# A change to a kernel

A Trainium2 kernel in raw Bass. Each change is traced through the code before it is run; then its result is given, and at the end why.

## The inputs

From the reference program:

~~~python
D_MODEL = 1024
BATCH = 1
SEQ = 512
DEPTH = 2
HGRN_HEADS = 4
HGRN_KEY = 128
HGRN_VAL = 128
HGRN_KW = HGRN_HEADS * HGRN_KEY
HGRN_VW = HGRN_HEADS * HGRN_VAL
HGRN_CHUNK = 64
POOL_WINDOWS = (2, 4, 8, 16)
POOL_GROUP = 128
POOL_WIDTH = POOL_GROUP * len(POOL_WINDOWS)
FOX_HEADS = 16
FOX_HEAD_DIM = 64
FOX_WIDTH = FOX_HEADS * FOX_HEAD_DIM
FOX_BLOCK = 128
EVEN_IN = 2 * HGRN_KW + 2 * HGRN_VW + 2 * POOL_WIDTH
EVEN_MIX = HGRN_VW + POOL_WIDTH
ODD_IN = 4 * FOX_WIDTH + FOX_HEADS
N_EVEN = (DEPTH + 1) // 2
N_ODD = DEPTH // 2
EPS = 1e-6
N_MIXERS = 3
CHUNK = 64
D_FF = 2816
LN_EPS = 1e-5
NORM_EPS = 1e-6
DN_ALPHA = (2 * DEPTH) ** 0.25
DN_BETA = (8 * DEPTH) ** -0.25
GLA_HEADS = 4
GLA_DK = D_MODEL // (2 * GLA_HEADS)
GLA_DV = D_MODEL // GLA_HEADS
GLA_KEY = GLA_HEADS * GLA_DK
GLA_VAL = GLA_HEADS * GLA_DV
GLA_RANK = 16
GLA_TAU = 16.0
GLA_SPLITS = (GLA_KEY, GLA_KEY, GLA_VAL, GLA_VAL, GLA_RANK)
RET_HEADS = 4
RET_DK = D_MODEL // RET_HEADS
ROPE_BASE = 10000.0
def setup_inputs(seed=0):
    out = dict(first_inputs(seed))
    for name, value in second_inputs(seed + 1).items():
        if name != "x":
            out[name + "_2"] = value
    return out
def setup_inputs(seed=0):
    import zlib
    import numpy as np
    out = dict(_drawn_inputs(seed))
    spreads = {}
    factors = {'hgrn_lb': 6.727,
     'hgrn_onorm_g': 6.816,
     'pool_scale': 7.462,
     'fox_qnorm_g': 8.0,
     'fox_knorm_g': 8.0,
     'gla_b_gate_2': 6.227,
     'gla_norm_g_2': 8.0,
     'ret_norm_g_2': 8.0}
    for name, (base, spread) in spreads.items():
        noise = np.random.default_rng([zlib.crc32(name.encode()), seed]).standard_normal(out[name].shape)
        drawn = base * np.exp(spread * noise) if base else spread * noise
        out[name] = __import__('jax').numpy.asarray(drawn.astype(out[name].dtype))
    for name, factor in factors.items():
        out[name] = (out[name] * factor).astype(out[name].dtype)
    return out
~~~

## The kernel

This version passes the check below. Parts that the changes do not touch are left out, as marked.

~~~python
from collections import defaultdict
from contextlib import ExitStack, contextmanager
import numpy as np
import concourse.bass as bass
from concourse import mybir
F32 = mybir.dt.float32
F32R = mybir.dt.float32r
I32 = mybir.dt.int32
ALU = mybir.AluOpType
ACT = mybir.ActivationFunctionType
AX = mybir.AxisListType.X
P = 128
T = 512
NT = T // P
D = 1024
KD = D // P
# ... lines 17 to 19 left out
NH = 4
# ... lines 21 to 24 left out
ALPHA = 4.0 ** 0.25
NEG = -1e30
CREDIT = 512
LEVELS = (1, 2, 4, 8, 16, 32, 64)
def _columns():
    at, out = 0, {}
# ... lines 31 to 60 left out
    rope = np.stack([np.cos(ang), np.sin(ang)], axis=1).astype(np.float32)
# ... lines 62 to 67 left out
    def __init__(self, prog, value, loop):
        self.prog, self.value, self.loop = prog, value, loop
class Progress:
    def __init__(self, k, name, eng, inc=1, credit=0):
        self.k, self.name, self.eng, self.inc = k, name, eng, inc
        self.sem = k.sem("s_" + name)
        self.n = credit
        self.seen = {}
        k.progs.append(self)
    def wait(self, *tokens):
        for t in tokens:
            if isinstance(t, str):
                self.k.wait_noted(self, t)
            elif isinstance(t, (list, tuple)):
                self.wait(*t)
            elif t is not None:
                self.k.wait_token(self, t)
class Kernel:
    def __init__(self, nc, ctx, counts):
        self.nc, self.ctx, self.counts = nc, ctx, counts
        self.loop, self.progs, self.noted, self.found = None, [], {}, {}
    def sem(self, name):
        return self.ctx.enter_context(self.nc.semaphore(name))
    def wait_token(self, me, t):
        L = self.loop
        if L is not None and t.loop is L:
            key = (t.prog.name, L.name)
            if me.seen.get(key, -1) < t.value:
                me.seen[key] = t.value
# ... lines 97 to 105 stand in the diff
        if L is None or (got and got[0].loop is L):
            for t in got:
# ... lines 108 to 114 stand in the diff
                continue
            key = (prog, L.name, "last")
            if me.seen.get(key, -1) < off:
                me.seen[key] = off
# ... lines 119 to 142 stand in the diff
            yield i
            self.loop = None
        L.end()
        self.weights.end_loop(n, pieces)
class Loop:
    def __init__(self, k, name, n, pieces):
        self.k, self.name, self.n, self.pieces = k, name, n, pieces
        known = k.counts.get(name)
        self.dry = known is None
# ... lines 152 to 158 stand in the diff
        per = {p.name: p.n - self.start[p.name] for p in self.k.progs}
        last = {a: [(t.prog.name, t.value - self.start[t.prog.name]) for t in b]
# ... lines 161 to 167 stand in the diff
class Weights:
    def __init__(self, k, raw, hi, lo):
        self.k, self.raw, self.hi, self.lo = k, raw, hi, lo
        self.loaded = [k.sem(f"s_loaded{s}") for s in range(SLOTS)]
        self.rounded = [k.sem(f"s_rounded{s}") for s in range(SLOTS)]
        self.split = [k.sem(f"s_split{s}") for s in range(SLOTS)]
        for s in range(SLOTS):
            k.nc.vector.sem_inc(self.split[s], 1)
        self.n = {what: [0] * SLOTS for what in ("load", "convert", "use")}
    def number(self, what, s, k=1, plus=0):
        L, n = self.k.loop, self.n[what][s]
# ... lines 179 to 185 left out
    def load(self, s, halves):
# ... lines 187 to 189 left out
        for dst, src in halves:
            sp.dma_start(dst, src).then_inc(self.loaded[s], 16)
    def convert(self, s, gate=None):
# ... lines 193 to 196 left out
        else:
            nc.gpsimd.wait_ge(self.loaded[s], self.number("convert", s, k=32))
            po = k.prog("pool")
            po.wait("gate")
            raw = self.raw[:, s, :].rearrange("p (c n) -> p c n", n=D)
            ins = nc.gpsimd.tensor_tensor(raw, raw, gate.unsqueeze(1).broadcast_to((P, 2, D)), ALU.mult)
            ins.then_inc(po.sem, 1)
            po.n += 1
            k.prog("act").wait(Token(po, po.n, k.loop))
        k.prog("act").wait(f"used{s}")
        nc.scalar.activation(self.hi[:, s, :], self.raw[:, s, :], ACT.Copy).then_inc(self.rounded[s], 1)
# ... lines 208 to 212 left out
        self.k.nc.tensor.wait_ge(self.split[s], self.number("use", s, plus=1))
# ... lines 214 to 218 left out
def emit(nc, ctx, k, a):
    def sb(name, shape, dt=F32, c=ctx):
        return c.enter_context(nc.sbuf_tensor(name, shape, dt))
    psum = ctx.enter_context(nc.psum_tensor("psum", [P, 8, T], F32))
    bank = [psum[:, b, :] for b in range(8)]
    acc = sb("acc", [P, NT, D])
    h_hi, h_lo = sb("h_hi", [P, KD, T], F32R), sb("h_lo", [P, KD, T], F32R)
    w_raw = sb("w_raw", [P, SLOTS, PIECE])
    w_hi, w_lo = sb("w_hi", [P, SLOTS, PIECE], F32R), sb("w_lo", [P, SLOTS, PIECE], F32R)
    oh_hi, oh_lo = sb("oh_hi", [P, 2, T], F32R), sb("oh_lo", [P, 2, T], F32R)
# ... lines 229 to 237 stand in the diff
        return consts[:, at + lo:at + lo + (size - lo if n is None else n)]
    ident, ones = const("ident"), const("ones")
    PE = Progress(k, "pe", nc.tensor, credit=CREDIT)
    SC = Progress(k, "act", nc.scalar, credit=CREDIT)
    VE = Progress(k, "dve", nc.vector, credit=CREDIT)
    PO = Progress(k, "pool", nc.gpsimd, credit=CREDIT)
    SP = Progress(k, "sp", nc.sync)
    for e in (PE, SC, VE, PO):
        e.eng.sem_inc(e.sem, CREDIT)
    W = k.weights = Weights(k, w_raw, w_hi, w_lo)
    def do(e, ins, note=None):
        ins.then_inc(e.sem, e.inc)
        e.n += e.inc
        t = Token(e, e.n, k.loop)
        if note:
            k.noted[note] = [t]
        return t
    def note(name, *tokens):
        k.noted[name] = [t for t in tokens if t is not None]
    queues = {}
    def dma(name, out, in_, eng=None):
        if name not in queues:
            queues[name] = Progress(k, "dma_" + name, eng or nc.gpsimd, inc=16)
        q = queues[name]
        return do(q, q.eng.dma_start(out, in_))
    def act(out, in_, func, *waits, **kw):
        SC.wait(*waits)
        return do(SC, nc.scalar.activation(out, in_, func, **kw))
    def tt(out, x, y, op, *waits, e=VE):
        e.wait(*waits)
        return do(e, e.eng.tensor_tensor(out, x, y, op))
    def ts(out, x, s1, s2, op0, op1, *waits, e=VE):
        e.wait(*waits)
        if s2 is None:
            return do(e, e.eng.tensor_scalar(out, x, s1, None, op0))
        return do(e, e.eng.tensor_scalar(out, x, s1, s2, op0, op1))
    def stt(out, x, s, y, op0, op1, *waits):
        VE.wait(*waits)
        return do(VE, nc.vector.scalar_tensor_tensor(out, x, s, y, op0, op1))
    def recip(out, x, *waits):
        VE.wait(*waits)
        return do(VE, nc.vector.reciprocal(out, x))
    def enter_scratch():
        for e in (SC, VE, PO, PE):
            e.wait("scratch")
    def wait_apart(*tokens):
        VE.wait(*tokens, "spare")
        do(VE, nc.vector.memset(spare[:], 0.0), "spare")
    mult, add, sub = ALU.mult, ALU.add, ALU.subtract
# ... lines 287 to 290 left out
    def project(s, c, b, last=True):
        PE.wait(f"bank{b}", "h7")
        for kk in range(KD):
# ... lines 294 to 299 left out
    def project_steps(s, b0, b1):
        PE.wait(f"bank{b0}", f"bank{b1}")
        for kk in range(KD):
            PE.wait(f"h{kk}")
# ... lines 304 to 309 left out
        done = do(PE, ins, f"used{s}")
# ... lines 311 to 316 left out
    def project_tokens(s, banks, c0=0, n=256, last=True):
        per = T // n
        done = []
        for t in range(NT):
            b = banks[t // per]
            if t % per == 0:
                PE.wait(f"bank{b}", "h7")
            o = bank[b][:, (t % per) * n:(t % per + 1) * n]
            for kk in range(KD):
# ... lines 326 to 329 left out
                ins = nc.tensor.matmul(o, h_hi[:, kk, x], w_lo[:, s, w], start=False, stop=kk == KD - 1)
            if t == NT - 1 and last:
                done.append(do(PE, ins, f"used{s}"))
            elif t % per == per - 1:
                done.append(do(PE, ins))
        return done
    def split_oh(c, value, *waits, hi=oh_hi, lo=oh_lo, free="oh"):
# ... lines 337 to 343 stand in the diff
            b = 4 + j % 4
            x, w = slice(t * P, (t + 1) * P), slice(c * D + n * T, c * D + (n + 1) * T)
            nc.tensor.matmul(bank[b][:], hi[:, c, x], w_hi[:, s, w], start=first, stop=False)
            nc.tensor.matmul(bank[b][:], lo[:, c, x], w_hi[:, s, w], start=False, stop=False)
            return nc.tensor.matmul(bank[b][:], hi[:, c, x], w_lo[:, s, w], start=False, stop=last)
        def evacuate(j, done):
            t, n = outs[j]
            b = 4 + j % 4
            dst = acc[:, t, n * T:(n + 1) * T]
            e = stt(dst, bank[b][:], scale, dst, mult, add, done, "acc")
            note(f"bank{b}", e)
            return e
        PE.wait(ready[0])
        for j in range(4):
            PE.wait(f"bank{4 + j}")
            part(j, order[0], True, False)
        PE.wait(ready[1])
        last = None
        for j in range(8):
            if j >= 4:
                PE.wait(f"bank{4 + j % 4}")
                part(j, order[0], True, False)
            ins = part(j, order[1], False, True)
            if j == 7:
                done = do(PE, ins, f"used{s}")
                note(free, done)
# ... lines 370 to 376 stand in the diff
        v = m.rearrange("(k p) n -> p k n", p=P)
        W.load(s, [(wview(s)[:, :, c * P:(c + 1) * P], v[:, :, bass.ds(cols[c], P)]) for c in range(2)])
    def load_wide(s, m, col):
# ... lines 380 to 383 left out
    def sigmoid_part(tmp, x, *waits):
        t = act(tmp, x, ACT.Exp, *waits, scale=-1.0)
# ... lines 386 to 388 left out
    t_x = dma("x", acc[:], a["x"].rearrange("b (t p) d -> p (b t) d", p=P))
    k.noted["acc"] = [t_x]
    vrow = val[:, 0, 0:2 * P].rearrange("p (g n) -> p g n", n=P)
    po_t = do(PO, nc.gpsimd.memset(vrow, 0.0))
# ... lines 393 to 398 stand in the diff
    vec, at = {}, 0
    PO.wait(po_t)
    for name, src, n in (
# ... lines 402 to 410 left out
        vec[name] = at
        at += n
    for name, src in (("qnorm", a["fox_qnorm_g"]), ("knorm", a["fox_knorm_g"])):
        for half in range(2):
            t_v = dma("vec", vrow[at:at + 1, 0, half * DH:(half + 1) * DH], src)
        vec[name] = at
# ... lines 417 to 425 left out
    SC.wait(t_tr)
    t_vc = act(vcol[:].rearrange("p g n -> p (g n)"), bank[0][:, 0:2 * P], ACT.Copy)
    note("bank0", t_vc)
    def vc(name, j, n=1, g=0):
        return vcol[:, g, bass.ds(vec[name] + j, n)]
# ... lines 431 to 443 left out
    cond = sb("cond", [P, 8])
    sg = sb("sg", [P, 8])
    t = sigmoid_part(sg[:], vc("c", 0, 8))
    t_cond = tt(cond[:], vc("c", 0, 8), sg[:], mult, t)
    mod = sb("mod", [P, 2, 24])
    first = ctx.enter_context(ExitStack())
# ... lines 450 to 456 stand in the diff
        PE.wait(f"bank{b}", t_cond)
        for j in range(6):
            r, n = j % AR, base + j // AR + 1
            SP.wait(f"ada{r}")
            nc.sync.dma_start(ada_raw[:, r, :].rearrange("p (k n) -> p k n", n=P),
                              w[:, :, bass.ds(i * 768 + j * P, P)]).then_inc(ada_loaded[r], 16)
            nc.tensor.wait_ge(ada_loaded[r], i * 32 + 16 * n)
            for kk in range(KD):
                ins = nc.tensor.matmul(bank[b][:, j:j + 1], ada_raw[:, r, kk * P:(kk + 1) * P],
                                       cond[:, kk:kk + 1], start=kk == 0, stop=kk == KD - 1)
            t = do(PE, ins, f"ada{r}")
        t = tt(mod[:, l, bass.ds(i * 6, 6)], bank[b][:, 0:6], vc("ada_b", l * 24 + i * 6, 6), add, t)
# ... lines 469 to 522 stand in the diff
        t3 = ts(ex[:, 2, :], ex[:, 1, :], edge[:, 1:2], None, mult, None, t2)
        PE.wait(t3, f"bank{b0}", f"bank{b1}")
        for n, (b, o, j, rhs) in enumerate(((b0, 0, 0, q0[:, P:2 * P]), (b0, 1, 0, ex[:, 0, :]), (b0, 2, 0, ex[:, 2, :]),
# ... lines 526 to 536 left out
    def diag_scores(kk, qq, b, *waits):
        PE.wait(f"bank{b}", *waits)
# ... lines 539 to 550 left out
    def masked_diag(ST, mask, kk, qq, b, *waits):
        t = diag_scores(kk, qq, b, *waits)
        return t, keep_diag(ST, mask, b, t)
    def head_values(b, v, c, ST, *waits):
        PE.wait(f"bank{b}", *waits)
        for j in range(NT):
            ins = nc.tensor.matmul(bank[b][:, j * P:T], v[:, j, c * P:(c + 1) * P],
# ... lines 558 to 560 left out
        return x.rearrange("p (j n) -> p j n", n=n)
    with ExitStack() as c2:
# ... lines 563 to 576 stand in the diff
        do(PO, nc.gpsimd.memset(ST[:], 0.0))
        do(PO, nc.gpsimd.memset(s_qs[:], 0.0))
# ... lines 579 to 585 stand in the diff
            PO.wait("e_pw")
            t_pw = dma("pool_w", s_pw[:], a["pool_w"][0][bass.ds(i, 1)].rearrange("g c d -> (g c) d"))
# ... lines 588 to 598 left out
            VE.wait(t)
# ... lines 600 to 633 left out
            ready = level_operands(0)
            td = diag_scores(s_key[:], s_q[:], 6, t_key, t_q)
            next(steps)
            for n in range(len(LEVELS)):
# ... lines 638 to 642 left out
                ready = after
                next(steps)
            u = keep_diag(ST[:], const("level", (len(LEVELS) - 1) * P, P), 6 + len(LEVELS) % 2, td)
# ... lines 646 to 652 stand in the diff
            t = act(s_u[:, 0, 16:16 + T], bank[0][:], ACT.Copy, tu, "e_u")
            t_u = act(s_E[:, 0, :], bank[0][:], ACT.Copy, "e_E0")
            note("bank0", t_u)
            nc.scalar.preload_act_table_set("natural_log_exp_and_others")
            VE.wait(t_u)
            for n in range(4):
                sh = 2 ** n
                src, dst = s_u[:, n % 2, :], s_u[:, (n + 1) % 2, :]
# ... lines 661 to 672 left out
            r1 = split_oh(1, s_gb, t)
            note("e_qs0", r1)
            tp = head_values(2, s_v[:], 0, ST[:], u, t_v, t_cr)
# ... lines 676 to 679 left out
            t = do(PE, nc.tensor.matmul(bank[3][:], ones, s_sq, start=True, stop=True))
            t = act(s_rs, bank[3][:], ACT.Ln, t, scale=1.0 / P, bias=eps[:, 0:1])
            note("bank3", t)
# ... lines 683 to 700 stand in the diff
        hi, lo = sb(name + "_hi", [P, KD, P], F32R, ctx2), sb(name + "_lo", [P, KD, P], F32R, ctx2)
        t0 = dma(name, raw[:], m.rearrange("(k p) n -> p k n", p=P)[:, :, col:col + 16])
        t1 = do(PO, nc.gpsimd.memset(hi[:].bitcast(F32), 0.0))
        t2 = do(PO, nc.gpsimd.memset(lo[:].bitcast(F32), 0.0))
        t3 = act(hi[:, :, 0:16], raw[:], ACT.Copy, t0, t2)
        t4 = tt(lo[:, :, 0:16], raw[:], hi[:, :, 0:16].bitcast(F32), sub, t3)
        PE.wait(t4, "h7", f"bank{b}")
        for kk in range(KD):
            ins = three(bank[b][:], hi[:, kk, :], lo[:, kk, :], h_hi[:, kk, :], h_lo[:, kk, :],
                        kk == 0, kk == KD - 1)
        return do(PE, ins)
    def log_sigmoid(out, tmp, xb, *waits):
        t = act(tmp, xb, ACT.Abs, *waits)
# ... lines 714 to 724 stand in the diff
        with ExitStack() as c3:
            t = narrow(odd_w, 4096, 0, c3, "fl")
# ... lines 727 to 730 left out
            PO.wait(t)
            t1 = do(PO, nc.gpsimd.memset(tmp[:], 1.0))
            VE.wait(t1, t)
# ... lines 734 to 744 left out
        def head_norm(dst, g, src, b, *waits):
            tb = []
            for c in range(2):
                t = act(o_sq[:, c, :], bank[src + c][:], ACT.Square, waits[c], "o_S0")
# ... lines 749 to 752 left out
            for c in range(2):
                t = act(o_rs[:, c, :], bank[b + c][:], ACT.Ln, tb[c], f"o_PT{c}", scale=1.0 / DH, bias=eps[:, 0:1])
                note(f"bank{b + c}", t)
                t = act(o_rs[:, c, :], o_rs[:, c, :], ACT.Exp, t, scale=-0.5)
                t = stt(dst[:, c, :], bank[src + c][:], g, o_rs[:, c, :], mult, mult, t, "o_qk")
# ... lines 758 to 764 stand in the diff
            W.convert(1)
            for hh in range(4):
# ... lines 767 to 795 left out
            def scores(n):
# ... lines 797 to 810 left out
                VE.wait(y)
# ... lines 812 to 861 left out
            PE.wait("bank4", "bank5", ready[-1])
            for c in range(2):
# ... lines 864 to 868 left out
                if c == 0:
                    r0 = r
# ... lines 871 to 894 stand in the diff
            t = act(f_s[:, s, :], bank[2 * s][:], ACT.Silu, tg, f"f_h{s}")
            note(f"bank{2 * s}", t)
            t = tt(f_h[:, s, :], f_s[:, s, :], bank[2 * s + 1][:], mult, t, tu)
            note(f"bank{2 * s + 1}", t)
# ... lines 899 to 905 stand in the diff
            W.convert(1)
            W.convert(2)
            W.use(0)
            r0 = hidden(0)
            if more:
                W.convert(0)
# ... lines 912 to 954 stand in the diff
            enter_scratch()
            low = sb("g_low", [16, T], c=c2)
            with ExitStack() as c3:
# ... lines 958 to 960 left out
                note("scratch", t_low)
            enter_scratch()
# ... lines 963 to 979 stand in the diff
                load_rows(1, a["gla_w_out_2"][0], (i * 256, i * 256 + P))
                PO.wait("g_wg")
                t_wg = dma("w_gate", g_wg[:], a["gla_w_gate_2"][0][:, bass.ds(i * P, P)])
# ... lines 983 to 988 left out
                VE.wait(t, "g_c")
# ... lines 990 to 1036 left out
                PE.wait(t_v, *k.noted["bank5"], *k.noted["bank4"])
# ... lines 1038 to 1042 left out
                for c in range(2):
                    PE.wait(tsq[c])
                    ins = nc.tensor.matmul(bank[0][:], ones, g_sq[:, c, :], start=c == 0, stop=c == 1)
# ... lines 1046 to 1050 left out
                for c in range(2):
# ... lines 1052 to 1054 left out
                    r.append(split_oh(c, g_r[:, c, :], u))
                note("g_x", u)
                note("g_sq", u)
# ... lines 1058 to 1095 stand in the diff
                for s in range(2):
                    load_rows(s, a["ret_w_out_2"][0], (i * 512 + s * 256, i * 512 + s * 256 + P))
                W.convert(1)
# ... lines 1099 to 1137 left out
                for q in range(NT):
                    PE.wait(f"bank{q}")
                    for j in range(q + 1):
                        ins = nc.tensor.matmul(bank[q][:], ST[:, j, (q - j) * P:(q - j + 1) * P], r_v[:, j, :],
                                               start=j == 0, stop=j == q)
                    tp = do(PE, ins)
                    VE.wait(tp)
                    t = do(VE, nc.vector.bn_stats(stat[:, q, 0:6], bank[q][:]))
                    wait_apart(t)
                    t = do(VE, nc.vector.bn_aggr(stat[:, q, 12:14], stat[:, q, 0:6]))
                    t = act(stat[:, q, 14:15], stat[:, q, 13:14], ACT.Ln, t, bias=eps[:, 0:1])
# ... lines 1149 to 1155 stand in the diff
                r = []
                for c in range(4):
                    PE.wait(f"bank{4 + c}")
# ... lines 1159 to 1164 left out
                note("r_g", x)
                W.convert(1)
                W.use(0)
# ... lines 1168 to 1189 stand in the diff
        "gla_w_out_2", "ret_w_in_2", "ret_norm_g_2", "ret_w_out_2"]
def kernel(**inputs):
    import numpy as _np
# ... lines 1193 to 1197 left out
    counts = {}
    for _ in range(2):
# ... lines 1200 to 1203 left out
        counts = build(nc, a, counts)
    r = _run(nc, [{f"in_{n}": v for n, v in arrays.items()}], core_ids=[0])
    return r.results[0]["out"]
~~~

## The check

Each version is built for the chip and then run in the instruction-level simulator with its race detector on. The run must end, and the outputs must be finite and agree with the reference within bounds. A version can fail by a data race, a semaphore race, a deadlock, NaN or inf, wrong values, a read of memory that it has not written, or a refusal by the build. The simulator fills memory that was never written with NaN and refuses most reads of bytes that still belong to an earlier tile.

## Change 1, to the kernel above

~~~diff
--- before.py
+++ after.py
@@ -97,9 +97,9 @@
                 me.eng.wait_ge(t.prog.sem, L.i * L.per(t.prog) + t.value if L.per(t.prog) else t.value)
             return
         value = t.value if t.loop is None else t.value + (t.loop.n - 1) * t.loop.per(t.prog)
-        if me.seen.get(t.prog.name, -1) < value:
-            if L is None:
-                me.seen[t.prog.name] = value
+        key = t.prog.name if L is None else (t.prog.name, L.name, "before")
+        if max(me.seen.get(t.prog.name, -1), me.seen.get(key, -1)) < value:
+            me.seen[key] = value
             me.eng.wait_ge(t.prog.sem, value)
     def wait_noted(self, me, name):
         L, got = self.loop, self.noted.get(name, [])
@@ -108,7 +108,7 @@
                 self.wait_token(me, t)
             return
         for t in got:
-            self.wait_token_before(me, t)
+            self.wait_token(me, t)
         for prog, off in L.last.get(name, []):
             p = self.prog(prog)
             if (me.seen.get((prog, L.name), -1)) >= 0:
@@ -119,24 +119,11 @@
                 value = L.start[prog] + off - L.per(p)
                 assert value > 0 or L.dry, (name, prog, value)
                 me.eng.wait_ge(p.sem, L.i * L.per(p) + max(value, 1))
-    def wait_token_before(self, me, t):
-        value = t.value if t.loop is None else t.value + (t.loop.n - 1) * t.loop.per(t.prog)
-        if me.seen.get(t.prog.name, -1) < value:
-            L = self.loop
-            if L.dry:
-                L.hoist.append((me.name, t.prog.name, value))
-            else:
-                raise AssertionError("a wait of the first round was not met before the loop")
     def prog(self, name):
         return next(p for p in self.progs if p.name == name)
     @contextmanager
     def rounds(self, name, n, pieces):
         L = Loop(self, name, n, pieces)
-        for me, prog, value in self.counts.get(name, {}).get("hoist", []):
-            m = self.prog(me)
-            if m.seen.get(prog, -1) < value:
-                m.seen[prog] = value
-                m.eng.wait_ge(self.prog(prog).sem, value)
         with self.nc.Fori(0, n) as i:
             L.i = i
             self.loop = L
@@ -152,7 +139,6 @@
         self.pers = {} if self.dry else known["per"]
         self.last = {} if self.dry else known["last"]
         self.start = defaultdict(int, {p.name: p.n for p in k.progs})
-        self.hoist = []
     def per(self, prog):
         return self.pers.get(prog.name, 0)
     def end(self):
@@ -161,7 +147,7 @@
                 for a, b in self.k.noted.items() if b and b[0].loop is self}
         if not self.dry:
             assert per == self.pers and last == self.last, self.name
-        self.k.found[self.name] = {"per": per, "last": last, "hoist": self.hoist}
+        self.k.found[self.name] = {"per": per, "last": last}
         self.pers = per
         for p in self.k.progs:
             p.n = self.start[p.name] + self.n * per[p.name]
@@ -229,9 +215,10 @@
     consts = sb("consts", [P, NCOLS])
     vcol = sb("vcol", [P, 2, P])
     eps = sb("eps", [P, 3])
+    alpha = sb("alpha", [P, 1])
     zero8, spare = sb("zero8", [P, KD]), sb("spare", [P, 1])
     col8 = sb("col8", [P, 2, KD])
-    val = sb("val", [P, 2, T])
+    val = sb("val", [P, 4, T])
     stat = sb("stat", [P, NT, 24])
     def const(name, lo=0, n=None):
         at, size = COLS[name]
@@ -337,7 +324,7 @@
         t1 = act(hi[:, c, :], value, ACT.Copy, free, *waits)
         t2 = tt(lo[:, c, :], value, hi[:, c, :].bitcast(F32), sub, t1)
         return t2
-    def out_step(s, ready, scale=1.0, order=(0, 1), hi=oh_hi, lo=oh_lo, free="oh"):
+    def out_step(s, ready, scale=1.0, order=(0, 1), hi=oh_hi, lo=oh_lo, free="oh", then=None):
         outs = [(t, n) for t in range(NT) for n in range(2)]
         def part(j, c, first, last):
             t, n = outs[j]
@@ -370,7 +357,11 @@
             else:
                 done = do(PE, ins)
             last = evacuate(j, done)
+            if then and j % 2 == 1:
+                then.tile(j // 2, last)
         note("acc", last)
+        if then:
+            then.features()
     def wview(s, n=256):
         return w_raw[:, s, :].rearrange("p (k n) -> p k n", n=n)
     def load_columns(s, m, cols):
@@ -393,6 +384,7 @@
     do(PO, nc.gpsimd.memset(eps[:, 0:1], EPS))
     do(PO, nc.gpsimd.memset(eps[:, 1:2], LN_EPS))
     do(PO, nc.gpsimd.memset(zero8[:], 0.0))
+    do(PO, nc.gpsimd.memset(alpha[:], ALPHA))
     t_eps = do(PO, nc.gpsimd.memset(eps[:, 2:3], 1.0))
     for e in (SC, VE, PE):
         e.wait(t_consts, t_eps)
@@ -450,7 +442,6 @@
     gate = sb("gate", [P, D], c=first)
     AR = 3
     ada_buf = ctx.enter_context(ExitStack())
-    ada_raw = sb("ada_raw", [P, AR, 1024], c=ada_buf)
     ada_loaded = [k.sem(f"s_ada_loaded{r}") for r in range(AR)]
     def ada_group(l, i, base, b):
         w = a["ada_w"][l].rearrange("(k p) n -> p k n", p=P)
@@ -469,54 +460,120 @@
         note(f"bank{b}", t)
         note("mod", t)
     even_w, odd_w = a["even_w_in"][0], a["odd_w_in"][0]
-    with k.rounds("ada0", 4, []) as i:
-        ada_group(0, i, 0, 7)
-    def modulated_norm(l, ctx2):
-        xn = sb(f"xn{l}", [P, NT, D], c=ctx2)
-        t = ts(col8[:, 0, :], mod[:, l, 8:16], 1.0, None, add, None, "mod", "col8")
-        t_s = tt(col8[:, 0, :], col8[:, 0, :], vc("norm_g", l * 8, 8), mult, t)
-        for j in range(KD):
-            t = ts(val[:, j % 2, 0:P], ident, mod[:, l, 16 + j:17 + j], None, mult, None,
-                   "mod", f"val{j % 2}")
-            PE.wait(t, f"bank{j // 4}")
-            tp = do(PE, nc.tensor.matmul(bank[j // 4][:, (j % 4) * P:(j % 4 + 1) * P], ones,
-                                         val[:, j % 2, 0:P], start=True, stop=True))
-            note(f"val{j % 2}", tp)
-            if j % 4 == 3:
-                t = act(gate[:, (j // 4) * T:(j // 4 + 1) * T], bank[j // 4][:], ACT.Copy, tp)
-                note(f"bank{j // 4}", t)
-        note("gate", t)
-        ssq = stat[:, :, 0]
-        for tt_ in range(NT):
-            t = act(xn[:, tt_, :], acc[:, tt_, :], ACT.Square, "acc", accum_out=stat[:, tt_, 0:1])
-        t = act(stat[:, :, 1], ssq, ACT.Ln, t, scale=1.0 / D, bias=eps[:, 0:1])
-        t = act(stat[:, :, 1], stat[:, :, 1], ACT.Exp, t, scale=-0.5)
-        for q in range(NT):
-            t = ts(xn[:, q, :], acc[:, q, :], stat[:, q, 1:2], None, mult, None, t)
-        to_features(xn, col8[:, 0, :], mod[:, l, 0:8], t, t_s)
-    def to_features(src, g, b, *waits):
-        PE.wait(*waits)
-        for j in range(8):
-            PE.wait(f"bank{j}")
+    diag4 = val[:, 3, :].rearrange("p (t n) -> p t n", n=P)
+    class Boundary:
+        def __init__(self, gain, shift, by_diag=False):
+            self.gain, self.shift, self.by_diag = gain, shift, by_diag
+            self.ready = [None] * NT
+        def tile(self, t, ready):
+            self.ready[t] = ready
+        def features(self):
+            lo4, hi4 = range(4), range(4, KD)
+            order = ((0, lo4), (1, lo4), (0, hi4), (1, hi4), (2, lo4), (2, hi4), (3, lo4), (3, hi4))
+            for t, chunks in order:
+                PE.wait(self.ready[t])
+                rhs = diag4[:, t, :] if self.by_diag else ident
+                for j in chunks:
+                    if t == 0:
+                        PE.wait(f"bank{j}")
+                    o, x = bank[j][:, t * P:(t + 1) * P], acc[:, t, j * P:(j + 1) * P]
+                    if self.by_diag:
+                        ins = nc.tensor.matmul(o, x, rhs, start=True, stop=True)
+                    else:
+                        ins = nc.tensor.transpose(o, x, rhs)
+                done = do(PE, ins)
+                if t == 3 and chunks is lo4:
+                    done4 = done
+            note("transposed", done)
+            if self.by_diag:
+                note("val3", done)
+            g, b = self.gain, self.shift
+            def parts(j):
+                d = done4 if j < 4 else done
+                x, v = bank[j][:], val[:, j % 4, :]
+                hi = act(h_hi[:, j, :], x, ACT.Identity, d, scale=g[:, j:j + 1], bias=b[:, j:j + 1])
+                if j % 2 == 1:
+                    f = act(v, x, ACT.Identity, d, f"val{j % 4}", scale=g[:, j:j + 1], bias=b[:, j:j + 1])
+                else:
+                    f = ts(v, x, g[:, j:j + 1], b[:, j:j + 1], mult, add, d, f"val{j % 4}")
+                note(f"bank{j}", hi, f)
+                return hi, f
+            made = [parts(0)]
+            for j in range(KD):
+                if j + 1 < KD:
+                    made.append(parts(j + 1))
+                hi, f = made[j]
+                t = tt(h_lo[:, j, :], val[:, j % 4, :], h_hi[:, j, :].bitcast(F32), sub, hi, f)
+                note(f"val{j % 4}", t)
+                note(f"h{j}", t)
+            self.rest()
+        def rest(self):
+            pass
+    class Modulated(Boundary):
+        def __init__(self, l):
+            t = ts(col8[:, 0, :], mod[:, l, 8:16], 1.0, None, add, None, "mod", "col8")
+            self.cols = tt(col8[:, 0, :], col8[:, 0, :], vc("norm_g", l * 8, 8), mult, t)
+            SC.wait(self.cols)
+            super().__init__(col8[:, 0, :], mod[:, l, 0:8], by_diag=True)
+        def tile(self, t, ready):
+            x = stat[:, t, 0:1]
+            r = act(val[:, 0:2, :], acc[:, t, :].rearrange("p (a b) -> p a b", a=2), ACT.Square, ready,
+                    "val0", "val1", accum_out=x)
+            note("val0", r)
+            note("val1", r)
+            r = act(x, x, ACT.Ln, r, scale=1.0 / D, bias=eps[:, 0:1])
+            r = act(x, x, ACT.Exp, r, scale=-0.5)
+            self.ready[t] = ts(diag4[:, t, :], ident, x, None, mult, None, r, "transposed")
+    def spread_gate(l):
+        v = val[:, 0:2, :].rearrange("p a (j n) -> p (a j) n", n=P)
+        t = tt(v, ident.unsqueeze(1).broadcast_to((P, KD, P)),
+               mod[:, l, 16:24].unsqueeze(2).broadcast_to((P, KD, P)), mult, "mod", "val0", "val1", "val2", "val3")
+        for c in range(2):
+            PE.wait(t, f"bank{c}")
+            tp = do(PE, nc.tensor.matmul(bank[c][:], ones, val[:, c, :], start=True, stop=True))
+            note(f"val{c}", tp)
+            t_g = act(gate[:, c * T:(c + 1) * T], bank[c][:], ACT.Copy, tp, "gate")
+            note(f"bank{c}", t_g)
+        note("gate", t_g)
+    with ExitStack() as c2:
+        NP = 3 * D // 256
+        RING = 6
+        first_w = sb("ada_first", [P, RING, KD * 256], c=c2)
+        w0 = a["ada_w"][0].rearrange("(k p) n -> p k n", p=P)
+        def fetch(n):
+            SP.wait(f"ada_free{n % RING}")
+            note(f"arrived{n}", dma(f"ada_first{n % RING}", first_w[:, n % RING, :].rearrange("p (k n) -> p k n", n=256),
+                                    w0[:, :, n * 256:(n + 1) * 256], nc.sync))
+        for n in range(RING):
+            fetch(n)
+        def first_columns(n0, n1, b):
+            PE.wait(f"bank{b}", t_cond)
+            for n in range(n0, n1):
+                PE.wait(f"arrived{n}")
+                for c in range(2):
+                    for kk in range(KD):
+                        ins = nc.tensor.matmul(bank[b][:, 2 * n + c:2 * n + c + 1],
+                                               first_w[:, n % RING, kk * 256 + c * P:kk * 256 + (c + 1) * P],
+                                               cond[:, kk:kk + 1], start=kk == 0, stop=kk == KD - 1)
+                t = do(PE, ins, f"ada_free{n % RING}")
+                if n + RING < NP:
+                    fetch(n + RING)
+            cols = slice(2 * n0, 2 * n1)
+            t = tt(mod[:, 0, cols], bank[b][:, cols], vc("ada_b", 2 * n0, 2 * (n1 - n0)), add, t)
+            note(f"bank{b}", t)
+            note("mod", t)
+            return t
+        for e in (SC, VE, PE):
+            e.wait(t_x)
+        first_columns(0, 2 * NP // 3, 7)
+        start = Modulated(0)
         for t in range(NT):
-            for j in range(KD):
-                done = do(PE, nc.tensor.transpose(bank[j][:, t * P:(t + 1) * P],
-                                                  src[:, t, j * P:(j + 1) * P], ident))
-        for j in range(KD):
-            v = val[:, j % 2, :]
-            if j % 2 == 0:
-                t = act(v, bank[j][:], ACT.Identity, done, f"val{j % 2}", scale=g[:, j:j + 1], bias=b[:, j:j + 1])
-            else:
-                t = ts(v, bank[j][:], g[:, j:j + 1], b[:, j:j + 1], mult, add, done, f"val{j % 2}")
-            note(f"bank{j}", t)
-            t = act(h_hi[:, j, :], v, ACT.Copy, t)
-            t = tt(h_lo[:, j, :], v, h_hi[:, j, :].bitcast(F32), sub, t)
-            note(f"val{j % 2}", t)
-            note(f"h{j}", t)
-        note("transposed", done)
-    with ExitStack() as c2:
-        modulated_norm(0, c2)
-    note("scratch", *k.noted["transposed"])
+            start.tile(t, None)
+        start.features()
+        first_columns(2 * NP // 3, NP, 0)
+        spread_gate(0)
+    note("scratch", *k.noted["gate"])
+    ada_raw = sb("ada_raw", [P, AR, 1024], c=ada_buf)
     def cross_tiles(q0, kend, edge, ex, ST, vw, b0, b1, *waits):
         t1 = ts(ex[:, 0, :], q0[:, 2 * P:3 * P], edge[:, 1:2], None, mult, None, *waits)
         t2 = ts(ex[:, 1, :], q0[:, 3 * P:4 * P], edge[:, 2:3], None, mult, None)
@@ -563,14 +620,14 @@
         enter_scratch()
         s_q, s_key, s_cum = (sb(n, [P, T], c=c2) for n in ("e_q", "e_key", "e_cum"))
         s_v = sb("e_v", [P, NT, P], c=c2)
-        s_ga = sb("e_ga", [P, T], c=c2)
+        s_ga, s_ex = val[:, 1, :], val[:, 0, 0:3 * P].rearrange("p (a n) -> p a n", n=P)
         s_u = sb("e_u", [P, 2, 16 + T], c=c2)
         s_d, s_E = sb("e_d", [P, 2, T], c=c2), sb("e_E", [P, 2, T], c=c2)
         s_qs, s_ks = sb("e_qs", [P, 2, T], c=c2), sb("e_ks", [P, 2, T], c=c2)
         s_q0, s_kend = sb("e_q0", [P, T], c=c2), sb("e_kend", [P, T], c=c2)
         s_gb = s_ks[:, 0, :]
         s_f = s_kend
-        s_ex, s_edge = sb("e_ex", [P, 3, P], c=c2), sb("e_edge", [P, NT], c=c2)
+        s_edge = sb("e_edge", [P, NT], c=c2)
         ST = sb("e_ST", [P, NT * 640], c=c2)
         s_sq, s_rs = s_qs[:, 1, :], s_ks[:, 1, :]
         s_pw = sb("e_pw", [P, P], c=c2)
@@ -579,7 +636,7 @@
         do(PO, nc.gpsimd.memset(s_ks[:], 0.0))
         t_z = do(PO, nc.gpsimd.memset(s_u[:], 0.0))
         SC.wait(t_z); VE.wait(t_z)
-        def even_body(i):
+        def even_body(i, then=None):
             load_columns(0, even_w, (i * P, i * P + 512))
             load_columns(1, even_w, (i * P + 1024, i * P + 1536))
             load_columns(2, even_w, (i * P + 2048, i * P + 2560))
@@ -646,7 +703,7 @@
             tu = tgb = k.noted["project"][0]
             note("e_key", td)
             note("e_q", td)
-            t_ga = act(s_ga[:], bank[3][:], ACT.Silu, tga, "e_ga")
+            t_ga = act(s_ga, bank[3][:], ACT.Silu, tga, "e_ga")
             note("bank3", t_ga)
             t_gb = act(s_gb, bank[1][:], ACT.Silu, tgb, "e_qs0")
             note("bank1", t_gb)
@@ -683,18 +740,20 @@
             t = act(s_rs, s_rs, ACT.Exp, t, scale=-0.5)
             t = stt(s_rs, bank[2][:], vc("onorm", i), s_rs, mult, mult, t)
             note("bank2", t)
-            t = tt(s_ga[:], s_ga[:], s_rs, mult, t, t_ga)
+            t = tt(s_ga, s_ga, s_rs, mult, t, t_ga)
             note("e_qs1", t)
-            r0 = split_oh(0, s_ga[:], t)
+            r0 = split_oh(0, s_ga, t)
             note("e_ga", r0)
-            ada_group(1, i, 8, 7)
+            ada_group(1, i, 0, 7)
             W.convert(0)
             W.use(1)
-            out_step(1, (r1, r0), order=(1, 0))
+            out_step(1, (r1, r0), order=(1, 0), then=then and then())
         W.convert(0)
-        with k.rounds("even", NH, [0, 1, 2, 1]) as i:
+        with k.rounds("even", NH - 1, [0, 1, 2, 1]) as i:
             even_body(i)
-    note("scratch", *k.noted["acc"])
+        even_body(NH - 1, then=lambda: Modulated(1))
+        spread_gate(1)
+    note("scratch", *k.noted["h7"], *k.noted["gate"])
     ada_buf.close()
     def narrow(m, col, b, ctx2, name):
         raw = sb(name + "_raw", [P, KD, 16], c=ctx2)
@@ -714,11 +773,6 @@
         t = act(tmp, tmp, ACT.Exp, t, scale=-1.0)
         t = act(tmp, tmp, ACT.Ln, t, bias=eps[0:tmp.shape[0], 2:3])
         return stt(out, xb, 0.0, tmp, ALU.min, sub, t)
-    with ExitStack() as c2:
-        enter_scratch()
-        modulated_norm(1, c2)
-        note("scratch", *k.noted["transposed"])
-    odd_w = a["odd_w_in"][0]
     with ExitStack() as c2:
         enter_scratch()
         cum = sb("o_cum", [FOX_H, T], c=c2)
@@ -758,7 +812,7 @@
                 note(f"bank{src + c}", t)
                 note(f"o_PT{c}", t)
             return t
-        def odd_body(i):
+        def odd_body(i, then=None):
             for s, col in ((0, 0), (1, 1024), (2, 2048), (0, 3072)):
                 load_wide(s, odd_w, i * 256 + col)
             load_rows(1, a["odd_w_out"][0], (i * 256, i * 256 + P))
@@ -871,24 +925,67 @@
             note("o_g", x)
             W.convert(0)
             W.use(1)
-            out_step(1, (r0, r))
-        with k.rounds("odd", 4, [0, 1, 2, 0, 1]) as i:
+            out_step(1, (r0, r), then=then)
+        class Plain(Boundary):
+            def rest(self):
+                PO.wait("transposed")
+                note("acc", do(PO, nc.gpsimd.tensor_tensor(
+                    acc[:], acc[:], alpha[:, 0:1].unsqueeze(2).broadcast_to((P, NT, D)), mult)))
+        with k.rounds("odd", 3, [0, 1, 2, 0, 1]) as i:
             odd_body(i)
-        note("scratch", *k.noted["acc"])
+        odd_body(3, then=Plain(const("ones"), zero8))
+        note("scratch", *k.noted["acc"], *k.noted["h7"])
     first.close()
-    enter_scratch()
-    to_features(acc, const("ones"), zero8, "acc")
-    for q in range(NT):
-        t = ts(acc[:, q, :], acc[:, q, :], ALPHA, None, mult, None, "transposed")
-    note("acc", t)
     lng, lnb = sb("lng", [P, D]), sb("lnb", [P, D])
-    def ffn(l, w, last=False):
+    class LayerNorm(Boundary):
+        def __init__(self, l, m, final=False):
+            at = (l * 3 + m) * KD
+            self.final, self.out = final, []
+            PO.wait("ln_vec")
+            dma("ln_vec", lng[:], a["ln_g_2"][l, m].partition_broadcast(P))
+            self.vec = dma("ln_vec", lnb[:], a["ln_b_2"][l, m].partition_broadcast(P))
+            super().__init__(vcol[:, 1, at:at + 8], vcol[:, 1, 48 + at:56 + at])
+        def begin(self):
+            if not self.final:
+                act(lng[:], lng[:], ACT.Copy, self.vec, scale=ALPHA)
+                self.vec = act(lnb[:], lnb[:], ACT.Copy, scale=ALPHA)
+            return self
+        def tile(self, t, ready):
+            s = stat[:, t, :]
+            VE.wait(ready)
+            for n in range(2):
+                r = do(VE, nc.vector.bn_stats(s[:, 6 * n:6 * n + 6], acc[:, t, n * T:(n + 1) * T]))
+            VE.wait(r)
+            r = do(VE, nc.vector.bn_aggr(s[:, 12:14], s[:, 0:12]))
+            mean, rstd, shift = s[:, 12:13], s[:, 14:15], s[:, 15:16]
+            r = act(rstd, s[:, 13:14], ACT.Ln, r, bias=eps[:, 1:2])
+            r = act(rstd, rstd, ACT.Exp, r, scale=-0.5)
+            if not self.final:
+                r = stt(shift, mean, -1.0, rstd, mult, mult, r)
+                self.ready[t] = act(acc[:, t, :], acc[:, t, :], ACT.Identity, r, scale=rstd, bias=shift)
+                return
+            r = stt(acc[:, t, :], acc[:, t, :], mean, lng[:], sub, mult, r, self.vec)
+            r = stt(acc[:, t, :], acc[:, t, :], rstd, lnb[:], mult, add, r)
+            SP.wait(r)
+            self.out.append(dma("out", a["out"].rearrange("b (t p) d -> t p (b d)", p=P)[t], acc[:, t, :], nc.sync))
+        def features(self):
+            if self.final:
+                SP.wait(self.out[-1])
+            else:
+                super().features()
+        def rest(self):
+            for t in range(NT):
+                g = tt(acc[:, t, :], acc[:, t, :], lng[:], mult, "transposed", self.vec, e=PO)
+                g = tt(acc[:, t, :], acc[:, t, :], lnb[:], add, g, e=PO)
+            note("acc", g)
+            note("ln_vec", g)
+    def ffn(l, w):
         with ExitStack() as c2:
             enter_scratch()
             f_s, f_h = sb(f"f_s{l}{w}", [P, 2, T], c=c2), sb(f"f_h{l}{w}", [P, 2, T], c=c2)
-            ffn_rounds(f_s, f_h, l, w, last)
-            note("scratch", *k.noted["acc"])
-    def ffn_rounds(f_s, f_h, l, w, last):
+            ffn_rounds(f_s, f_h, l, w)
+            note("scratch", *k.noted["acc"], *k.noted["h7"])
+    def ffn_rounds(f_s, f_h, l, w):
         w_in, w_out = a["ffn_w_in_2"][l, w], a["ffn_w_out_2"][l, w]
         def hidden(s):
             tg = tu = project_pair(s, 2 * s, 2 * s + 1)
@@ -899,7 +996,7 @@
             r = split_oh(s, f_h[:, s, :], t)
             note(f"f_h{s}", r)
             return r
-        def body(i, more=True):
+        def body(i, more=True, then=None):
             load_columns(0, w_in, (i * 256, i * 256 + DFF))
             load_columns(1, w_in, (i * 256 + P, i * 256 + P + DFF))
             load_rows(2, w_out, (i * 256, i * 256 + P))
@@ -912,43 +1009,14 @@
             W.use(1)
             r1 = hidden(1)
             W.use(2)
-            out_step(2, (r0, r1), scale=0.5)
+            out_step(2, (r0, r1), scale=0.5, then=then)
         n = DFF // 256
+        final = (l, w) == (1, 1)
         nc.scalar.preload_act_table(ACT.Silu)
-        with k.rounds(f"ffn{l}{w}", n - last, [0, 1, 2]) as i:
+        then = LayerNorm(l, 2 * w, final)
+        with k.rounds(f"ffn{l}{w}", n - 1, [0, 1, 2]) as i:
             body(i)
-        if last:
-            body(n - 1, more=False)
-    def layer_norm(l, m, final=False):
-        at = (l * 3 + m) * KD
-        PO.wait("ln_vec")
-        dma("ln_vec", lng[:], a["ln_g_2"][l, m].partition_broadcast(P))
-        t_vec = dma("ln_vec", lnb[:], a["ln_b_2"][l, m].partition_broadcast(P))
-        VE.wait("acc")
-        for q in range(NT):
-            for n in range(2):
-                t = do(VE, nc.vector.bn_stats(stat[:, q, 6 * n:6 * n + 6], acc[:, q, n * T:(n + 1) * T]))
-        VE.wait(t)
-        for q in range(NT):
-            t = do(VE, nc.vector.bn_aggr(stat[:, q, 12:14], stat[:, q, 0:12]))
-        t = act(stat[:, :, 14], stat[:, :, 13], ACT.Sqrt, t, bias=eps[:, 1:2])
-        t = recip(stat[:, :, 14], stat[:, :, 14], t)
-        for q in range(NT):
-            t = ts(acc[:, q, :], acc[:, q, :], stat[:, q, 12:13], stat[:, q, 14:15], sub, mult, t)
-        if not final:
-            to_features(acc, vcol[:, 1, at:at + 8], vcol[:, 1, 48 + at:56 + at], t)
-            t = k.noted["transposed"][0]
-        scale = 1.0 if final else ALPHA
-        for q in range(NT):
-            g = stt(acc[:, q, :], acc[:, q, :], scale, lng[:], mult, mult, t, t_vec)
-            g = stt(acc[:, q, :], lnb[:], scale, acc[:, q, :], mult, add, g)
-            if final:
-                SP.wait(g)
-                t_out = dma("out", a["out"].rearrange("b (t p) d -> t p (b d)", p=P)[q], acc[:, q, :], nc.sync)
-        note("acc", g)
-        note("ln_vec", g)
-        if final:
-            SP.wait(t_out)
+        body(n - 1, more=not final, then=then.begin())
     def gla():
         m = a["gla_w_in_2"][0]
         with ExitStack() as c2:
@@ -963,17 +1031,17 @@
             g_wg = sb("g_wg", [16, P], c=c2)
             g_q, g_k, g_x, g_l, g_c64, g_c128 = (sb("g_" + n, [P, T], c=c2)
                                                 for n in ("q", "k", "x", "l", "c64", "c128"))
-            g_v, g_r = sb("g_v", [P, NT, 256], c=c2), sb("g_r", [P, 2, T], c=c2)
+            g_v, g_r = sb("g_v", [P, NT, 256], c=c2), val[:, 1:3, :]
             g_E, g_d = sb("g_E", [P, 3, T], c=c2), sb("g_d", [P, 2, T], c=c2)
             g_qd, g_kinv, g_k64, g_q0, g_kend = (sb("g_" + n, [P, T], c=c2)
                                                 for n in ("qd", "kinv", "k64", "q0", "kend"))
-            g_ex, g_edge = sb("g_ex", [P, 3, P], c=c2), sb("g_edge", [P, NT], c=c2)
+            g_ex, g_edge = val[:, 0, 0:3 * P].rearrange("p (a n) -> p a n", n=P), sb("g_edge", [P, NT], c=c2)
             ST = sb("g_ST", [P, NT * 640], c=c2)
             g_sq, g_rs = g_d, g_x
             t_z = do(PO, nc.gpsimd.memset(ST[:], 0.0))
             SC.wait(t_z); VE.wait(t_z); PE.wait(t_low)
             nc.scalar.preload_act_table_set("natural_log_exp_and_others")
-            def body(i):
+            def body(i, then=None):
                 load_columns(0, m, (i * P, i * P + 512))
                 load_wide(1, m, i * 256 + 1024)
                 load_wide(2, m, i * 256 + 2048)
@@ -1058,38 +1126,40 @@
                 note("g_r", r[1])
                 W.convert(0)
                 W.use(1)
-                out_step(1, r)
-            with k.rounds("gla", NH, [0, 1, 2, 1]) as i:
+                out_step(1, r, then=then)
+            then = LayerNorm(0, 1)
+            with k.rounds("gla", NH - 1, [0, 1, 2, 1]) as i:
                 body(i)
-            note("scratch", *k.noted["acc"])
+            body(NH - 1, then=then.begin())
+            note("scratch", *k.noted["acc"], *k.noted["h7"])
     def retention():
         m = a["ret_w_in_2"][0]
         with ExitStack() as c2:
             enter_scratch()
-            rope, dec = sb("r_rope", [P, 2, T], c=c2), sb("r_dec", [P, NH, T], c=c2)
-            t1 = dma("rope", rope[:], a["rope"])
+            cos, dec = sb("r_cos", [P, T], c=c2), sb("r_dec", [P, NH, T], c=c2)
+            sin, ng = val[:, 3, :], val[:, 2, :]
+            dma("rope", cos[:], a["rope"][:, 0, :])
+            t1 = dma("rope", sin, a["rope"][:, 1, :])
             t2 = dma("decay", dec[:], a["ret_decay"])
-            ng = sb("r_ng", [P, T], c=c2)
-            t3 = dma("ret_g", ng[:], a["ret_norm_g_2"][0].partition_broadcast(P))
+            t3 = dma("ret_g", ng, a["ret_norm_g_2"][0].partition_broadcast(P))
             VE.wait(t1, t2, t3)
             qr, kr = sb("r_q", [P, 2, T], c=c2), sb("r_k", [P, 2, T], c=c2)
             r_t = val
             r_v, r_g = sb("r_v", [P, NT, T], c=c2), sb("r_g", [P, NT, T], c=c2)
             ST = sb("r_ST", [P, NT, T], c=c2)
             o2_hi, o2_lo = sb("o2_hi", [P, 2, T], F32R, c2), sb("o2_lo", [P, 2, T], F32R, c2)
-            cos, sin = rope[:, 0, :], rope[:, 1, :]
             nc.scalar.preload_act_table_set("natural_log_exp_and_others")
             def rotate(dst, b, tks, *waits):
                 x1, x2 = bank[b][:], bank[b + 1][:]
-                t = tt(dst[:, 0, :], x1, cos, mult, *tks, *waits)
+                t = tt(dst[:, 0, :], x1, cos[:], mult, *tks, *waits)
                 u = tt(r_t[:, 0, :], x2, sin, mult)
                 t = tt(dst[:, 0, :], dst[:, 0, :], r_t[:, 0, :], sub, u)
                 t = tt(dst[:, 1, :], x1, sin, mult)
                 note(f"bank{b}", t)
-                u = tt(r_t[:, 1, :], x2, cos, mult)
+                u = tt(r_t[:, 1, :], x2, cos[:], mult)
                 note(f"bank{b + 1}", u)
                 return tt(dst[:, 1, :], dst[:, 1, :], r_t[:, 1, :], add, u)
-            def body(i):
+            def body(i, then=None):
                 for s, col in ((0, i * 256), (1, i * 256 + 1024), (2, i * 512 + 2048), (0, i * 512 + 2304),
                                (1, i * 512 + 4096), (2, i * 512 + 4352)):
                     load_wide(s, m, col)
@@ -1149,7 +1219,7 @@
                     t = act(stat[:, q, 14:15], stat[:, q, 14:15], ACT.Exp, t, scale=-0.5)
                     t = ts(r_t[:, q % 2, :], bank[q][:], stat[:, q, 12:13], stat[:, q, 14:15], sub, mult, t)
                     note(f"bank{q}", t)
-                    t = tt(r_t[:, q % 2, :], r_t[:, q % 2, :], ng[:], mult, t)
+                    t = tt(r_t[:, q % 2, :], r_t[:, q % 2, :], ng, mult, t)
                     t = tt(r_g[:, q, :], r_g[:, q, :], r_t[:, q % 2, :], mult, t, t_g)
                 note("pv", tp)
                 PE.wait(t)
@@ -1168,22 +1238,18 @@
                 out_step(0, r[0:2])
                 W.convert(0)
                 W.use(1)
-                out_step(1, r[2:4], hi=o2_hi, lo=o2_lo, free="o2")
-            with k.rounds("ret", NH, [0, 1, 2, 0, 1, 2, 0, 1]) as i:
+                out_step(1, r[2:4], hi=o2_hi, lo=o2_lo, free="o2", then=then)
+            then = LayerNorm(1, 1)
+            with k.rounds("ret", NH - 1, [0, 1, 2, 0, 1, 2, 0, 1]) as i:
                 body(i)
-            note("scratch", *k.noted["acc"])
+            body(NH - 1, then=then.begin())
+            note("scratch", *k.noted["acc"], *k.noted["h7"])
     ffn(0, 0)
-    layer_norm(0, 0)
     gla()
-    layer_norm(0, 1)
     ffn(0, 1)
-    layer_norm(0, 2)
     ffn(1, 0)
-    layer_norm(1, 0)
     retention()
-    layer_norm(1, 1)
-    ffn(1, 1, last=True)
-    layer_norm(1, 2, final=True)
+    ffn(1, 1)
 _INS = ["x", "c", "norm_g", "ada_w", "ada_b", "hgrn_lb", "even_w_in", "hgrn_onorm_g", "pool_w", "pool_scale",
         "even_w_out", "odd_w_in", "fox_b_f", "fox_qnorm_g", "fox_knorm_g", "odd_w_out", "ffn_w_in_2",
         "ffn_w_out_2", "ln_g_2", "ln_b_2", "gla_w_in_2", "gla_w_gate_2", "gla_b_gate_2", "gla_norm_g_2",
~~~

### Trace

1. Hunks, in order.
- `wait_token`: a token from outside a loop is waited for inside the body under key `"before"`; the hoist list and its waits go.
- New `alpha`; `val` grows from 2 to 4 rows (+4 KiB per partition).
- `out_step` gains `then.tile` after each odd `j` and `then.features()` at the end.
- `ada_raw` is allocated later; loop `ada0`, `modulated_norm` and `to_features` are replaced by `Boundary`, `Modulated`, `spread_gate` and a ring `first_w` of 6 slots with semaphores `dma_ada_first0..5`; banks 0 to 7.
- Even block: `s_ga` is `val[:,1]`, `s_ex` is `val[:,0]`; `ada_group` base 8 becomes 0; last round peeled with `Modulated(1)`.
- Odd block: last round peeled with `Plain`, Pool scales `acc`.
- `LayerNorm` replaces `layer_norm`; ffn, gla and retention peel their last round; `g_r`, `g_ex`, `sin`, `ng` move into `val`.

2. Waits. A `"before"` wait has an absolute value and is emitted once in the body, ahead of the first use. Trip 0 blocks on it; later trips pass it because the semaphores only rise. Waits do not alter `per` or `last`, so the assert in `end` sees the same counts in both builds.

3. Ring. `NP = 3072 // 256 = 12`; `first_w` is 6 × 2048 × 4 = 48 KiB. Pieces 0..5 load at once. Piece 0: PE waits `arrived0` (16), writes bank 7 columns 0, 1, notes `ada_free0`; `fetch(6)` makes SP wait on it before refilling slot 0, and `arrived6` is 32. Piece 5 triggers `fetch(11)`; pieces 6..11 fetch nothing. One DMA in flight per semaphore, so no wait is ambiguous. Each column's group finishes before the next `start=True`, so clearing the bank's bits costs no partial sum. `first_columns(0, 8, 7)` fills `mod[:,0,0:16]`, `first_columns(8, 12, 0)` fills 16..23 from bank 0 after `PE.wait("bank0")`.

4. `Modulated(0).tile`. Square writes `val[:,0:2]` ([P,2,512]) after `e.wait(t_x)`, with the sum in `stat[:,t,0]`; Ln and Exp each wait on `r`; `ts(diag4[:,t,:], ident, x, ...)` waits on `r`. In `features`, `PE.wait(self.ready[t])` precedes the matmuls, which give `acc` transposed times `diag(rstd)`. Does VectorE read `col8` as a scalar too early? It has waited on `r` from ScalarE, which ran `SC.wait(self.cols)` first; that chain covers it.

5. `parts(j)`: who touches `bank[j]`? For j = 0, `d = done4`.
- ScalarE: `hi = act(h_hi[:, j, :], x, ACT.Identity, d, ...)` reads all 512 columns of bank 0, waiting on `done4` only.
- VectorE: `f = ts(v, x, g.., b.., mult, add, d, f"val{j % 4}")` reads the same bank, waiting on `done4` and `val0`. `val0` is the Square of tile 3, long complete.

Does `f` wait on `hi`, or `hi` on `f`? Neither token list holds the other. The first instruction that names both is `tt(h_lo..., hi, f)`, issued after them. Both engines have drained their earlier work (PE's tile 3 matmuls depend on it), so one increment of `s_pe` releases both reads together. The Trainium skill, page "PSUM — Partial Sum Buffer", states that any two engines on one bank and quadrant at once raise a collision error, a ScalarE read against a VectorE read included, and that colliding readers get wrong data. The removed `to_features` read each bank from exactly one engine, and then fed `h_hi` from `v` in SBUF. The new pair is an unordered two-engine access to bank 0.

6. Remaining j. Odd j: both reads are on ScalarE, one engine only. j = 2: VectorE's `f` for bank 2 waits on `done4` and `val2`; ScalarE's `hi` for bank 2 waits on `done4` alone; again unordered. The same holds for 4 and 6 with `done`. PE still writing banks 4..7 while banks 0..3 are read touches different banks. `val[:,3]` is rewritten at j = 3 only after `note("val3", done)`, which protects `diag4`.

7. `spread_gate`. The `tt` waits on `mod` and `val0..val3`; PE waits on it and `bank{c}`; column `j*128+n` of `gate` receives `mod[n, l, 16+j]`, as before. `note("scratch", gate)` orders the even block's writes to `val[:,0]`, `val[:,1]` behind PE's reads.

8. `ada_group(1, i, 0, 7)`: `ada_loaded[r]` now starts at 0; i = 0 waits 16 then 32, i = 1 waits 48, 64, peeled i = 3 waits 112, 128. These match two loads per slot per round. `ada_raw` may lie over freed `first_w`; SP waited only for PE's pieces 0..5, and the waits inside `W.load` that could order it behind pieces 6..11 are left out.

9. `Modulated(1)`. Square overwrites `s_ga` and `s_ex`. It waits on `last`, the evacuation that waits on PE's `done`, and PE ran `PE.wait(ready[1])` on `r0`, the last reader of `s_ga`. In `features`, `PE.wait(f"bank{j}")` at t = 0 picks up the final evacuations of banks 4..7.

10. `Plain.rest` and `LayerNorm`. Pool writes `acc` after `"transposed"`; operands are all SBUF, legal for GpSimd; the add waits on `g`. The next `evacuate` waits on `"acc"`. `begin` waits on the second `ln_vec` DMA (full count of both), and `self.vec` becomes the later ScalarE token. `PO.wait("ln_vec")` guards the reload. `tile` chains bn_stats, bn_aggr, Ln, Exp, `stt`, Identity by tokens; `shift = -mean*rstd` is right. The final form waits for 64 on `dma_out`. The removed `enter_scratch()` before `lng` is replaced by the one in `ffn`, which runs before `LayerNorm.__init__`.

11. `val` in gla and retention. The DMAs into `val[:,2]`, `val[:,3]` follow `enter_scratch`, whose note holds `h7`, the last VectorE reader. `features` overwrites them only in the peeled round, behind `d`. Space nets to zero in retention, falls in gla, grows 0.5 KiB in the even block and 4 KiB in the odd one; the total cannot be formed without `NCOLS` and `SLOTS`.

12. Weighing. The unordered ScalarE and VectorE reads of bank 0 in `start.features()` occur on every schedule, at the first boundary, and repeat for each even j at every later one. The `ada_raw` overlap comes later and is only possible. No printed line gives a refusal by the build. The forecast is a data race in the form of a PSUM bank conflict on bank 0; the chance of a pass rests on the detector letting two reads of one bank go.

Verdict before the run: it fails with a data race (chance of passing: 24 in 100).

### Result

The version failed with a data race.

~~~text
PsumBankConflict: PSUM bank conflict (core 0): Activation READ(psum) and the earlier DVE READ(psum) both use PSUM bank 0, partitions 0-31, and nothing orders them: the earlier instruction is DVE instruction #21 and engine Activation is only synchronized with DVE instructions through #20.
Prior Instruction I-353 : DVE TensorScalarPtr wait:S[s_pe]>=529 out=[dt.float32@val_set:[[2048, 128], [1, 512]]] in=[dt.float32@psum_set:[[4096, 128], [1, 512]], dt.float32@col8_set:[[16, 128], [1, 1]], dt.float32@mod_set:[[48, 128], [1, 1]]] op0=AluOpType.mult reverse0=False op1=AluOpType.add reverse1=False apply_transpose=False is_tensor_scalar_addr=False is_scalar_tensor_tensor=False is_tensor_tensor_scan=False negate_second_output=False  update:S[s_dve]++1
Current Instruction I-351 : ACT Activation wait:S[s_pe]>=529 out=[dt.float32r@h_hi_set:[[4096, 128], [1, 512]]] in=[dt.float32@psum_set:[[4096, 128], [1, 512]], dt.float32@mod_set:[[48, 128], [1, 1]], dt.float32@col8_set:[[16, 128], [1, 1]], 0] func=ActivationFunctionType.Identity  update:S[s_act]++1
~~~

## Trying a fix

Step 5 found this fault: DVE #21, the `ts` of `parts(0)`, and Activation's `hi` both leave at `s_pe` 529 and read bank 0. Step 6 names even j. A repair must order `f` behind `hi`; a wait in the shared `ts` line covers all four even banks.

~~~diff
--- before.py
+++ after.py
@@ -496,5 +496,5 @@
                     f = act(v, x, ACT.Identity, d, f"val{j % 4}", scale=g[:, j:j + 1], bias=b[:, j:j + 1])
                 else:
-                    f = ts(v, x, g[:, j:j + 1], b[:, j:j + 1], mult, add, d, f"val{j % 4}")
+                    f = ts(v, x, g[:, j:j + 1], b[:, j:j + 1], mult, add, d, hi, f"val{j % 4}")
                 note(f"bank{j}", hi, f)
                 return hi, f
~~~

VectorE now reads an even bank only after ScalarE's read of it has completed; odd banks have one reader engine. `hi` precedes `f` in program order and never waits on it, so no cycle arises, and no increment or buffer is added. What may still show is the step 8 overlap of `ada_raw` with pieces 6 and 7 of `first_w`: the waits in `W.load` are left out, though its reload of slot 1 likely orders SP. That leaves a moderate risk. Chance of passing: 80 in 100.

The patched version passed the check.

The run confirms that the wait on `hi` ends the bank conflict and that no fault hid behind it in the simulator; the patched version was not run on a chip. The patch cures the fault. It orders the two reads for even j. The try's sentence that a repair must order `f` behind `hi` is too strong: feeding `h_hi` from `v` would instead leave one reader per bank. The forecast's remark on `W.load` was a guess at left-out lines; that overlap drew no report.

## Why change 1 failed

The rule comes from the Trainium skill, page "PSUM — Partial Sum Buffer": two engines on one bank and quadrant at once collide, reads against reads included. The same page says the chip raises an error status and colliding readers mostly get wrong data, so a run of the failing version on the chip could end with that status and wrong values.

The trace in hindsight. Steps 5 and 6 decided it, and they hold. The message settles the last step's doubt: the detector does flag two reads of one bank. Step 8's doubt, `ada_raw` over freed `first_w`, rested on left-out `W.load` waits; the patched version keeps those lines and drew no report, so it is no fault for the simulator, with the chip not run. Step 11 left the space total open for want of `NCOLS` and `SLOTS`; the build accepted it. Step 12 goes too far with "at every later one": the final `LayerNorm` overrides `features` and reads no bank there.

To carry over. When a change lets two of TensorE, ScalarE and VectorE access one PSUM bank in the same 32-partition quadrant, check that a wait or a chain of waits orders the two accesses, two reads included; a wait on the PE token that both share does not order them against each other.
